# A change to a kernel

A Trainium2 kernel in raw Bass for eight cores. Each change is traced through the code before it is run; then its result is given, and at the end why.

## The inputs

From the reference program:

~~~python
D_MODEL = 1024
BATCH = 8
SEQ = 2048
DEPTH = 4
DEC_BATCH = 128
DEC_SEQ = 4
PAST_LEN = 16384
PAGE_SIZE = 128
N_AB = (DEPTH + 1) // 2
N_C = DEPTH // 2
D_POOL = D_MODEL // 2
POOL_WINDOWS = (2, 4, 8, 16)
N_POOL_GROUPS = len(POOL_WINDOWS)
POOL_GROUP = D_POOL // N_POOL_GROUPS
POOL_HIST = max(POOL_WINDOWS) - 1
D_GMLP = D_MODEL // 2
GMLP_CHUNK = 128
H_GMLP = 4
GMLP_HEAD = D_GMLP // H_GMLP
D_IN_AB = D_POOL + 2 * D_GMLP
D_MIX_AB = D_POOL + D_GMLP
D_CONV = D_MODEL
CONV_WIDTH = 31
CONV_HIST = CONV_WIDTH - 1
D_FF = 4 * D_MODEL
EPS = 1e-6
kernel_name = 'pool_gmlp_conformer_hybrid_step'
def setup_inputs(seed: int = 0) -> dict:
    key = jax.random.key(seed)
    ks = jax.random.split(key, 24)
    f32 = jnp.float32
    def nrm(k, shape, s):
        return s * jax.random.normal(k, shape, f32)
    return {
        'x_prompt': nrm(ks[0], (BATCH, SEQ, D_MODEL), 1.0),
        'x_sample': nrm(ks[1], (DEC_BATCH, DEC_SEQ, D_MODEL), 1.0),
        'state_pool': nrm(ks[2], (N_AB, DEC_BATCH, POOL_HIST, D_POOL), 1.0),
        'state_conv': nrm(ks[3], (N_C, DEC_BATCH, CONV_HIST, D_CONV), 0.5),
        'norm_mix': 1.0 + nrm(ks[4], (DEPTH, D_MODEL), 0.02),
        'norm_ffn': 1.0 + nrm(ks[5], (DEPTH, D_MODEL), 0.02),
        'norm_final': 1.0 + nrm(ks[6], (D_MODEL,), 0.02),
        'ab_w_in': nrm(ks[7], (N_AB, D_MODEL, D_IN_AB), D_MODEL ** -0.5),
        'ab_pool_w': nrm(ks[8], (N_AB, N_POOL_GROUPS, POOL_GROUP, POOL_GROUP), POOL_GROUP ** -0.5),
        'ab_pool_scale': 1.0 + nrm(ks[9], (N_AB, D_POOL), 0.02),
        'ab_ln_g': 1.0 + nrm(ks[10], (N_AB, D_GMLP), 0.02),
        'ab_ln_b': nrm(ks[11], (N_AB, D_GMLP), 0.02),
        'ab_ws': nrm(ks[12], (N_AB, H_GMLP, GMLP_CHUNK, GMLP_CHUNK), GMLP_CHUNK ** -0.5),
        'ab_bs': 1.0 + nrm(ks[13], (N_AB, H_GMLP, GMLP_CHUNK), 0.02),
        'ab_w_out': nrm(ks[14], (N_AB, D_MIX_AB, D_MODEL), D_MIX_AB ** -0.5),
        'c_w_pw1': nrm(ks[15], (N_C, D_MODEL, 2 * D_CONV), D_MODEL ** -0.5),
        'c_w_dw': nrm(ks[16], (N_C, CONV_WIDTH, D_CONV), CONV_WIDTH ** -0.5),
        'c_b_dw': nrm(ks[17], (N_C, D_CONV), 0.02),
        'c_ln_g': 1.0 + nrm(ks[18], (N_C, D_CONV), 0.02),
        'c_ln_b': nrm(ks[19], (N_C, D_CONV), 0.02),
        'c_w_pw2': nrm(ks[20], (N_C, D_CONV, D_MODEL), D_CONV ** -0.5),
        'ffn_w1': nrm(ks[21], (DEPTH, D_MODEL, D_FF), D_MODEL ** -0.5),
        'ffn_w2': nrm(ks[22], (DEPTH, D_FF, D_MODEL), D_FF ** -0.5),
    }
~~~

## The kernel

This version passes the check below. Parts that the changes do not touch are left out, as marked.

~~~python
import numpy as np
import concourse.bass as bass
import concourse.mybir as mybir
from concourse.bass_utils import run_bass_kernel_spmd
F32 = mybir.dt.float32
BF16 = mybir.dt.bfloat16
U8 = mybir.dt.uint8
AF = mybir.ActivationFunctionType
ALU = mybir.AluOpType
NCORES = 8
D = 1024
SEQ = 2048
NS = 64
NSEQ = 16
NTOK = SEQ + NS
DEPTH = 4
EPS = 1e-6
CW = 31
PAGE = 8192
NB = 64
# ... lines 21 to 27 stand in the diff
PC_NFIN = 64
PC_PSCALE = 72
PC_BDW = 80
PC_CLG = 208
# ... lines 32 to 41 left out
    def up(self, key, by=1):
        self.n += by
        self.points[key] = self.n
        return self.sem, by
    def at(self, key):
        return self.sem, self.points.get(key, 0) if self.points.get("counting") else self.points[key]
# ... lines 48 to 51 left out
    def wait_ge(self, sem, val):
        if val > self.seen.get(sem.name, 0):
            self.seen[sem.name] = val
            self.e.wait_ge(sem, val)
# ... lines 56 to 58 left out
        self.of = {}
        self.freed = {}
    def take(self, key, freed, b=None):
# ... lines 62 to 64 left out
        before = self.freed.get(b)
        self.freed[b] = freed
        self.of[key] = b
# ... lines 68 to 72 left out
def write_program(tables):
# ... lines 74 to 98 left out
    w_pw2_d = din("c_w_pw2", [2, D, D])
# ... lines 100 to 109 left out
    PE, ACT, DVE, POOL, SP = (Engine(e) for e in (nc.tensor, nc.scalar, nc.vector, nc.gpsimd, nc.sync))
    def signal(name):
        return Signal(nc, name, tables.setdefault(name, {"counting": True}))
    d_const, d_blk = signal("d_const"), signal("d_blk")
    d_x = [signal("d_x%d" % i) for i in range(6)]
    d_abp, d_ws, d_hist, d_st, d_gv, d_old = (signal(n) for n in ("d_abp", "d_ws", "d_hist", "d_st", "d_gv", "d_old"))
    d_lnbc = signal("d_lnbc")
    d_w = [[signal("d_w%d_%d" % (s, j)) for j in range(2)] for s in range(4)]
    d_hc, d_shs, d_gl, d_pw2, d_sos = (signal(n) for n in ("d_hc", "d_shs", "d_gl", "d_pw2", "d_sos"))
    d_wP = [signal("d_wP%d" % j) for j in range(2)]
    d_sh = [[signal("d_sh%d_%d" % (c, j)) for j in range(2)] for c in range(8)]
    d_ev = [signal("d_ev%d" % j) for j in range(NEV)]
    d_y = signal("d_y")
    ssum = signal("ssum")
    hacc, oacc = signal("hacc"), signal("oacc")
    vacc, aacc, uacc, macc, gacc, pacc, rsum = (signal(n) for n in ("vacc", "aacc", "uacc", "macc", "gacc", "pacc", "rsum"))
    sacc, cacc, conv, lsum, csum = (signal(n) for n in ("sacc", "cacc", "conv", "lsum", "csum"))
    squared, logged, rooted = signal("squared"), signal("logged"), signal("rooted")
    relued, vgelu, acopied, ugelu, vlog, vroot, pmixed = (
# ... lines 129 to 134 stand in the diff
    halo, summed, zeroed = signal("halo"), signal("summed"), signal("zeroed")
    def sb(name, shape, dt=F32):
        return nc.alloc_sbuf_tensor(name, list(shape), dt)
    X = sb("X", [128, 8, NTOK])
    A = sb("A", [128, 8 * NTOK], BF16)
    Av = A[:].rearrange("p (c t) -> p c t", t=NTOK)
    ring = sb("ring", [128, 4, PAGE], BF16)
    pcols = sb("pcols_sb", [128, PC_N])
# ... lines 143 to 151 stand in the diff
    def wview(off, shape, dt):
        n = int(np.prod(shape)) * (4 if dt == F32 else 2)
        assert off % 4 == 0 and off + n <= WORKB, (off, n)
        ap = work[:, off:off + n].bitcast(dt)
        if len(shape) == 2:
            return ap.rearrange("p (a b) -> p a b", b=shape[1])
        if len(shape) == 3:
            return ap.rearrange("p (a b c) -> p a b c", b=shape[1], c=shape[2])
        return ap
    def rview(s, off, k, n):
        return ring[:, s, off:off + k * n].rearrange("p (k n) -> p k n", n=n)
    def pc(col):
        return pcols[:, col:col + 1]
    hids = [wview(20480 + 8192 * j, [8, 512], BF16) for j in range(2)]
    rbs = [wview(36864 + 2048 * j, [512], F32) for j in range(2)]
    Cst = wview(0, [4, 128], F32)
    wmT, wmTs = wview(2048, [4, 128], BF16), wview(3072, [4, 64], BF16)[0:64]
    invcnt = wview(3584, [4, 16], F32)
    zb = wview(3840, [4, 512], BF16)
    maskT, bdmask = wview(3840, [128], F32), wview(4352, [64], F32)[0:64]
    u_s, tmp_s = wview(5888, [4, NS], F32), wview(6912, [4, NS], F32)
    a_ext, as_ext = wview(7936, [4, 15 + 512], F32), wview(7936, [4, NSEQ, 19], F32)
    a_cmp = wview(16368, [4, NS], F32)
    vf = wview(17392, [4, 512], F32)
    lng_bc, lnb_bc = vf[:, 1, :], vf[:, 2, :]
    pbufs = [wview(25584 + 2108 * j, [527], F32) for j in range(2)]
    tmp = wview(29800, [512], F32)
    u = wview(31848, [4, 512], F32)
# ... lines 180 to 198 stand in the diff
    stage = ring[:, 2:4, :].rearrange("p a (c q s) -> p (a c) q s", q=8, s=SEQ // 8)
    Dv = ring[:].rearrange("p a n -> p (a n)").bitcast(F32).rearrange("p (c q s) -> p c q s", q=8, s=SEQ // 8)
    VA, U, OUT = 1, 2, 3
    PW1 = (0, 1)
# ... lines 203 to 208 left out
    def ps_mean(t):
        return 4 + 2 * (t % 2)
# ... lines 211 to 249 left out
    def x_ready(key, half=1):
# ... lines 251 to 258 left out
    def oct_(ap):
        return ap.rearrange("p (s q) -> p q s", q=8)
    def by8(ap):
        return ap.rearrange("p (q s) -> p q s", q=8)
    def smp(ap):
        return ap.rearrange("p (c t) -> p c t", t=NS)
    def cv(c, t):
        return Dv[:, c, :, 64 * t:64 * t + 64]
    def conv_landed(eng, l, blk):
        for j in range(NEV):
            eng.wait_ge(*d_ev[j].at((l, max(b for b in range(blk + 1) if b % NEV == j))))
    def last_x(l, t):
        return ("o", l - 1, 3, t, 7)
    def sp_program():
# ... lines 273 to 275 left out
        SP.e.dma_start(out=pcols[:], in_=pcols_d).then_inc(*d_const.up("pcols", 16))
# ... lines 277 to 299 left out
            SP.wait_ge(*d_st.at((l, "s")))
        for l in (1, 3):
            SP.wait_ge(*d_gl.at((l, "p")))
        SP.wait_ge(*d_old.at(3))
    def sp_ab_params(l):
        i = l // 2
        if l > 0:
            SP.wait_ge(*csum.at(("p", l - 1, 3, 7)))
        for dst, src in ((Cst, bs_d[i].partition_broadcast(128)), (maskT, maskT_d), (bdmask, bdmask_d),
                         (invcnt, invcnt_d)):
            SP.e.dma_start(out=dst, in_=src).then_inc(*d_abp.up(l, 16))
    def sp_ab(l):
        i = l // 2
        SP.e.dma_start(out=nps_old[i], in_=sp_tm[i, :, 4:15, :]).then_inc(*d_old.up(l, 16))
        SP.wait_ge(*vnorm.at((l, 3, 3)))
        SP.e.dma_start(out=lng_bc, in_=lng_d[i].partition_broadcast(128)).then_inc(*d_lnbc.up(l, 16))
        SP.e.dma_start(out=lnb_bc, in_=lnb_d[i].partition_broadcast(128)).then_inc(*d_lnbc.up(l, 16))
# ... lines 317 to 327 left out
        SP.e.dma_start(out=nps_new[i].rearrange("(c p) t -> p c t", p=128), in_=a_cmp).then_inc(*d_st.up((l, "s"), 16))
        SP.wait_ge(*vnorm.at((l, 4, "gv")))
        SP.e.dma_start(out=gv[i], in_=vf[:NS, 0, :]).then_inc(*d_gv.up(l, 16))
    def sp_c(l):
        i = l // 2
        SP.e.dma_start(out=ncs_old[i], in_=sc_tm[i, :, 4:30, :]).then_inc(*d_old.up(l, 16))
        SP.wait_ge(*glu.at((l, 4, 7)))
        SP.e.dma_start(out=ncs_new[i], in_=gl).then_inc(*d_gl.up((l, "s"), 16))
        SP.wait_ge(*stgs.at(l))
        SP.wait_ge(*zeroed.at((l, "new")))
        with nc.allow_non_contiguous_dma(reason="16 new columns"):
            for q in range(4):
                for ii in range(8):
                    SP.e.dma_start(out=gsP[q:128:8, ii:NB:8, 4, :],
                                   in_=stg_s[16 * ii:16 * ii + 16, :, q, :]).then_inc(*d_shs.up(l, 16))
        for c in range(8):
            shuffle_in(SP, 0, l, c, 0, NSH)
        SP.wait_ge(*glu.at((l, "new", 7)))
        with nc.allow_non_contiguous_dma(reason="small state rows"):
            SP.e.dma_start(out=ncp[i], in_=gl[:, :, 0:32]).then_inc(*d_gl.up((l, "p"), 16))
        for blk in range(NB):
# ... lines 349 to 356 left out
            SP.e.dma_start(out=Dv[16 * ii:16 * ii + 16, c, :, :], in_=evs[blk % NEV]).then_inc(*d_ev[blk % NEV].up((l, blk), 16))
# ... lines 358 to 363 left out
    def load(page, j, key, dst, src):
        POOL.e.dma_start(out=dst, in_=src).then_inc(*d_w[page][j].up(key, 16))
# ... lines 366 to 386 left out
    def pool_program():
# ... lines 388 to 394 left out
        POOL.e.dma_start(out=blk8[:], in_=blk8_d.rearrange("p (c r) -> p c r", r=8)).then_inc(*d_blk.up("blk", 16))
        for l in range(DEPTH):
            (pool_ab if l % 2 == 0 else pool_c)(l)
            if l % 2 == 0:
# ... lines 399 to 403 left out
                POOL.wait_ge(*pacc.at(("p", l, 4, 7)))
                load_w2(l, 1)
            else:
                POOL.wait_ge(*silued.at((l, 3, 3)))
                load_w1(l, 0)
                POOL.wait_ge(*silued.at((l, 3, 5)))
                load_w2(l, 0)
                POOL.wait_ge(*silued.at((l, 3, 7)))
# ... lines 412 to 415 left out
            for q in (2, 3):
                POOL.wait_ge(*hacc.at((l, q - 2, 4, 7)))
                load_w1(l, q)
                POOL.wait_ge(*oacc.at(("o", l, q - 2, 4, 7)))
                load_w2(l, q)
            if l + 1 < DEPTH:
# ... lines 422 to 427 left out
                POOL.wait_ge(*oacc.at(("o", l, 2, 4, 7)))
                if l % 2 == 0:
                    load_pw1(l + 1, 1)
                else:
                    load_u(l + 1)
                    POOL.wait_ge(*hacc.at((l, 3, 4, 7)))
                    load_out(l + 1)
                    POOL.wait_ge(*oacc.at(("o", l, 3, 4, 7)))
                    load_w1(l + 1, 0)
    def pool_ws(l):
        i = l // 2
        if l > 0:
            POOL.wait_ge(*csum.at(("p", l - 1, 3, 7)))
        POOL.e.dma_start(out=wmT, in_=wsT_d[i].rearrange("h s t -> s h t")).then_inc(*d_ws.up(l, 16))
        POOL.e.dma_start(out=wmTs, in_=wsTs_d[i].rearrange("h s t -> s h t")).then_inc(*d_ws.up(l, 16))
    def pool_ab(l):
        if l > 0:
            POOL.wait_ge(*csum.at(("p", l - 1, 3, 7)))
        POOL.e.memset(a_ext[:, :, 0:15], 0.0).then_inc(*halo.up((l, 0)))
        for T in range(5):
            if T < 4:
                POOL.wait_ge(*halo.at((l, T)))
            else:
                POOL.wait_ge(*d_hist.at(l))
            for g in range(4):
# ... lines 453 to 459 left out
                else:
                    cur, L = as_ext[:, g], 19
                    fin, *bufs = [b[:, 0:NSEQ * 19].rearrange("p (s l) -> p s l", l=19)
# ... lines 463 to 478 left out
    def shuffle_in(eng, j, l, c, i0, i1):
        eng.wait_ge(*glu.at((l, 3, c)))
# ... lines 481 to 483 left out
    def load_wP(l, c):
        POOL.e.dma_start(out=wPs[c % 2], in_=wP_d[l // 2, :, 8 * c:8 * c + 8, :]).then_inc(*d_wP[c % 2].up((l, c), 16))
    def pool_c(l):
        i = l // 2
        POOL.wait_ge(*oacc.at(("o", l - 1, 3, 4, 7)))
        POOL.wait_ge(*hid.at((l - 1, 3, 4, 7)))
        POOL.wait_ge(*d_gv.at(l - 1))
        POOL.e.memset(gsP[:, :, 4, :], 0.0).then_inc(*zeroed.up((l, "new")))
        POOL.e.memset(gluP[:, :, 0:HALO], 0.0).then_inc(*zeroed.up((l, "halo")))
        POOL.e.dma_start(out=gsP[:, :, 0:4, :], in_=scP[i]).then_inc(*d_hc.up(l, 16))
        load_wP(l, 0)
        load_wP(l, 1)
# ... lines 496 to 505 stand in the diff
        pe_norm(("a", 0, 0))
        for l in range(DEPTH):
            (pe_ab if l % 2 == 0 else pe_c)(l)
            pe_ffn(l)
    def pe_take(key, sig, point, b=None):
        b, before = banks.take(key, (sig, point), b)
        if before:
            PE.wait_ge(*before[0].at(before[1]))
        return b
    def pe_norm(key):
        n = TILES[key[2]].n
        b = pe_take(("n",) + key, logged, key)
        PE.wait_ge(*added.at(key))
        PE.e.matmul(psum[:, b, :n], lhsT=ones_b[:], rhs=norm_dst(key)[:, 0, :], start=True, stop=True).then_inc(*ssum.up(key))
    def mm8(out, lhs, rhs):
        for k in range(8):
            ins = PE.e.matmul(out, lhsT=lhs(k), rhs=rhs(k), start=(k == 0), stop=(k == 7), skip_group_check=True)
        return ins
    def pe_project(acc, key, w, ti):
        t = TILES[ti]
        for o in range(8):
            if ti < 4 or o == 0:
                b = pe_take(key + (o if ti < 4 else 7,), xnew, key + (o if ti < 4 else 7,))
            cols = psum[:, b, :] if ti < 4 else smp(psum[:, b, :])[:, o, :]
            ins = mm8(cols, lambda k: w[:, k, o * 128:(o + 1) * 128], lambda k: Av[:, k, t.x0:t.x0 + t.n])
            if ti < 4 or o == 7:
                ins.then_inc(*acc.up(key + (o,)))
    def pe_ffn(l):
        def hidden(q, ti):
            t, p, key = TILES[ti], w1_page(l, q), ffn_norm(l, q, ti)
            w1 = rview(p, 0, 8, 1024)
            for j in range(8):
# ... lines 538 to 548 left out
                ins = mm8(cols, lambda k: w1[:, k, j * 128:(j + 1) * 128], lambda k: Av[:, k, t.x0:t.x0 + t.n])
                if ti < 4 or j == 7:
                    ins.then_inc(*hacc.up((l, q, ti, j)))
        def outer(q, ti, key=None):
# ... lines 553 to 557 left out
            for o in range(8):
# ... lines 559 to 564 left out
                ins = mm8(cols, lambda k: w2[:, k, o * 128:(o + 1) * 128], lambda k: hb[:, k, :t.n])
                if ti < 4 or o == 7:
                    ins.then_inc(*oacc.up(point))
# ... lines 568 to 580 left out
    def pe_ab_gate(l, T):
        PE.wait_ge(*vnorm.at((l, T, 3 if T < 4 else "z")))
        for hd in range(4):
            if T < 4:
                b = pe_take(("g", l, T, hd), gpart, (l, T, hd))
                for k2 in range(4):
                    ins = PE.e.matmul(psum[:, b, 128 * k2:128 * k2 + 128], lhsT=zb[:, k2, hd * 128:(hd + 1) * 128],
                                      rhs=wmT[:, hd, :], start=(k2 == 0), stop=(k2 == 3), skip_group_check=True)
                ins.then_inc(*gacc.up((l, T, hd)))
# ... lines 590 to 592 left out
            ins = PE.e.matmul(smp(psum[:, b, :])[:, hd, :], lhsT=zb[:NS, 0, hd * 128:(hd + 1) * 128], rhs=wmTs[:, hd, :],
                              start=(hd == 0), stop=(hd == 3), skip_group_check=True)
            if hd == 3:
                ins.then_inc(*gacc.up((l, 4, 3)))
    def pe_ab_mix(l, T):
        t, pw = TILES[T], rview(U, 4096, 4, 128)
        PE.wait_ge(*d_w[U][1].at((l, "u")))
        for g in range(4):
# ... lines 601 to 603 left out
            ins = PE.e.matmul(psum[:, b, :] if T < 4 else smp(psum[:, b, :])[:, g, :], lhsT=pw[:, g, :],
                              rhs=Av[:, g, t.x0:t.x0 + t.n], start=True, stop=True, skip_group_check=True)
            ins.then_inc(*macc.up((l, T, g)))
    def pe_ab(l):
        w_v, w_a, w_u = rview(VA, 0, 8, 512), rview(VA, 4096, 8, 512), rview(U, 0, 8, 512)
        def four(acc, name, freed, T, w, mix=False):
            t = TILES[T]
            for c in range(4):
                if mix and c == 2 and T < 4:
                    pe_ab_mix(l, T - 1)
                if T < 4:
                    b = pe_take((name, l, T, c), freed, (l, T, c))
                elif c == 0:
                    b = pe_take((name, l, 4, 3), freed, (l, "cmp") if freed is acopied else (l, 4, 3))
                cols = psum[:, b, :] if T < 4 else smp(psum[:, b, :])[:, c, :]
                ins = mm8(cols, lambda k: w[:, k, c * 128:(c + 1) * 128], lambda k: Av[:, k, t.x0:t.x0 + t.n])
                if T < 4 or c == 3:
                    ins.then_inc(*acc.up((l, T, c)))
            if mix and T == 4:
                pe_ab_mix(l, 3)
        def proj(ti, key=None):
# ... lines 625 to 630 left out
        for T in range(5):
# ... lines 632 to 656 left out
    def pe_c(l):
        w_c, w_s = rview(PW1[0], 0, 8, D), rview(PW1[1], 0, 8, D)
        for ti in MIXT:
            t, h = TILES[ti], norm_dst(("c", l, ti))
            for c in range(8):
                if ti in C_NORM and c == 5:
                    pe_norm(("c", l, C_NORM[ti]))
                if ti < 4:
                    b1 = pe_take(("c", l, ti, c), glu, (l, ti, c) if ti < 3 else (l, "new", c))
                    b2 = pe_take(("s", l, ti, c), sigm, (l, ti, c))
                elif c == 0:
                    b1 = pe_take(("c", l, 4, 7), glu, (l, 4, 7))
                    b2 = pe_take(("s", l, 4, 7), sigm, (l, 4, 7))
# ... lines 670 to 674 left out
                ins = mm8(o2, lambda k: w_s[:, k, c * 128:(c + 1) * 128], lambda k: h[:, k, :])
                if ti < 4 or c == 7:
                    ins.then_inc(*sacc.up((l, ti, c)))
                ins = mm8(o1, lambda k: w_c[:, k, c * 128:(c + 1) * 128], lambda k: h[:, k, :])
                if ti < 4 or c == 7:
                    ins.then_inc(*cacc.up((l, ti, c)))
# ... lines 681 to 687 stand in the diff
                            skip_group_check=True)
                PE.wait_ge(*convsq.at((l, t, c)))
                PE.e.matmul(psum[:, ps_sq(t), :], lhsT=mean_b[:], rhs=sqb[t % 2], start=(c == 0), stop=(c == 7),
                            skip_group_check=True).then_inc(*lsum.up((l, t, c)))
        PE.wait_ge(*zeroed.at((l, "halo")))
        PE.wait_ge(*d_hc.at(l))
        PE.wait_ge(*d_shs.at(l))
        for blk in range(NB):
            c = blk // 8
            if blk % 8 == 0:
                PE.wait_ge(*d_sh[c][0].at((l, NSH - 1)))
                PE.wait_ge(*d_sh[c][1].at((l, 7)))
            if blk % 2 == 0:
                b = pe_take(("cv", l, blk // 2), convw, (l, blk + 1), blk // 2 % 3)
# ... lines 702 to 708 stand in the diff
            for d in range(ND):
# ... lines 710 to 746 stand in the diff
        act_squares(("a", 0, 0), 0)
        act_squares(("a", 0, 0), 1)
        act_root(("a", 0, 0))
        for l in range(DEPTH):
# ... lines 751 to 762 left out
    def act_log(key):
        n = TILES[key[2]].n
        ACT.wait_ge(*ssum.at(key))
        if key in norm_before:
            ACT.wait_ge(*normed.at(norm_before[key] + (7,)))
        ACT.e.activation(out=norm_rt(key)[:, :n], in_=psum[:, banks.of[("n",) + key], :n], func=AF.Ln, scale=1.0 / D,
                         bias=eps_t[:, 0:1]).then_inc(*logged.up(key))
    def act_exp(key):
        ACT.wait_ge(*logged.at(key))
        ACT.e.activation(out=norm_rt(key), in_=norm_rt(key), func=AF.Exp, scale=-0.5).then_inc(*rooted.up(key))
# ... lines 773 to 777 left out
        for n, (q, ti, j) in enumerate(evictions):
# ... lines 779 to 803 left out
    def act_ab_mix(l, T):
        t = TILES[T]
        for g in range(4):
            ACT.wait_ge(*macc.at((l, T, g)))
            ps = psum[:, banks.of["m", l, T, g], :] if T < 4 else smp(psum[:, banks.of["m", l, 4, 3], :])[:, g, :]
            ACT.e.activation(out=Av[:, g, t.x0:t.x0 + t.n], in_=ps, func=AF.Identity, scale=pc(PC_PSCALE + l // 2 * 4 + g)
                             ).then_inc(*pmixed.up((l, T, g)))
    def act_ab(l):
        ACT.wait_ge(*d_const.at("pcols"))
        def gelu_u(T):
            for c in range(4) if T < 4 else [3]:
# ... lines 815 to 819 left out
                if T < 4:
                    out, ps = u[:, c, :], psum[:, banks.of["u", l, T, c], :]
                else:
                    out, ps = u_s, smp(psum[:, banks.of["u", l, 4, 3], :])[:, 0:4, :]
                ACT.e.activation(out=out, in_=ps, func=AF.Gelu).then_inc(*ugelu.up((l, T, c)))
        for T in range(5):
# ... lines 826 to 837 left out
            if T == 4:
# ... lines 839 to 842 left out
                ps = smp(psum[:, banks.of["a", l, 4, 3], :])[:, 0:4, :]
                ACT.e.activation(out=as_ext[:, :, :, 15:19], in_=ps.rearrange("p c (s j) -> p c s j", j=4), func=AF.Copy
                                 ).then_inc(*acopied.up((l, 4)))
                ACT.e.activation(out=a_cmp, in_=ps, func=AF.Copy).then_inc(*acopied.up((l, "cmp")))
# ... lines 847 to 871 left out
    def act_c(l):
        i = l // 2
        n = 0
        for ti in MIXT:
            for c in range(8) if ti < 4 else [7]:
# ... lines 877 to 884 left out
                if n >= 2:
                    ACT.wait_ge(*glu.at(gates[n - 2]))
                ps, sg = psum[:, banks.of["s", l, ti, c], :], sgs[n % 2]
                ACT.e.activation(out=by8(sg) if ti < 4 else sg, in_=oct_(ps) if ti < 4 else ps, func=AF.Sigmoid
                                 ).then_inc(*sigm.up((l, ti, c)))
                gates = (gates if n else []) + [(l, ti, c) if ti < 3 or ti == 4 else (l, "new", c)]
# ... lines 891 to 893 left out
            if ti == 4:
                ACT.wait_ge(*glu.at((l, 4, 7)))
                ACT.e.activation(out=stg_s, in_=gl.rearrange("p c (s q) -> p c q s", q=4), func=AF.Copy
                                 ).then_inc(*stgs.up(l))
        def squares(c, pair):
            for t in pair:
                if c or t >= 2:
                    ACT.wait_ge(*lsum.at((l, t, c - 1) if c else (l, t - 2, 7)))
                ACT.e.activation(out=by8(sqb[t % 2]), in_=cv(c, t), func=AF.Square).then_inc(*convsq.up((l, t, c)))
        for blk in range(NB):
            ACT.wait_ge(*conv.at((l, blk | 1)))
# ... lines 905 to 915 stand in the diff
        squares(7, (0, 1))
# ... lines 917 to 923 stand in the diff
                ACT.wait_ge(*cstat.at((l, t)))
                ACT.e.activation(out=rs[t % 2], in_=rs[t % 2], func=AF.Ln, bias=eps_t[:, 0:1]).then_inc(*clog.up((l, t)))
            for t in tiles:
# ... lines 927 to 938 stand in the diff
            squares(c, (2, 3))
# ... lines 940 to 967 stand in the diff
    def dve_program():
        DVE.e.memset(ones_b[:], 1.0).then_inc(*ready.up("ones"))
        DVE.e.memset(mean_b[:], 1.0 / D).then_inc(*ready.up("mean"))
        DVE.e.memset(eps_t[:], EPS).then_inc(*ready.up("eps"))
        dve_add_chunks(("a", 0, 0))
# ... lines 973 to 979 left out
    def dve_ws(l):
        DVE.wait_ge(*d_abp.at(l))
        DVE.wait_ge(*d_ws.at(l))
        DVE.e.tensor_tensor(out=wmT, in0=wmT, in1=maskT.unsqueeze(1).to_broadcast([128, 4, 128]), op=ALU.mult
                            ).then_inc(*ready.up(("wmT", l)))
        DVE.e.tensor_tensor(out=wmTs, in0=wmTs, in1=bdmask.unsqueeze(1).to_broadcast([64, 4, 64]), op=ALU.mult
                            ).then_inc(*ready.up(("ws", l)))
    def dve_add_chunks(key):
        sq = norm_dst(key)
        DVE.wait_ge(*squared.at(key + (8,)))
        for w in (4, 2, 1):
            if w < 4:
                DVE.wait_ge(*added.at(key + (2 * w,)))
            DVE.e.tensor_tensor(out=sq[:, 0:w, :], in0=sq[:, 0:w, :], in1=sq[:, w:2 * w, :], op=ALU.add
                                ).then_inc(*added.up(key + (w,) if w > 1 else key))
    def dve_apply(key, c):
# ... lines 996 to 1000 left out
        DVE.e.scalar_tensor_tensor(out=out, in0=x, scalar=pc(norm_gain(key) + c), in1=r, op0=ALU.mult, op1=ALU.mult
                                   ).then_inc(*normed.up(key + (c,)))
    def dve_add(sig, key, ti):
        t, o = TILES[ti], key[-1]
        DVE.wait_ge(*sig.at(key))
        ps = psum[:, banks.of[key], :]
        if ti < 4:
# ... lines 1008 to 1013 stand in the diff
            if q == 0:
                DVE.wait_ge(*xnew.at(("p", l, ti, 7)))
# ... lines 1016 to 1024 stand in the diff
                t, key = TILES[ti], ffn_norm(l, q, ti)
                hb = hids[(5 * q + ti) % 2]
                for j in range(8) if ti < 4 else [7]:
                    DVE.wait_ge(*relued.at((l, q, ti, j)))
                    if q or ti > 1:
                        m = 5 * q + ti - 2
                        DVE.wait_ge(*oacc.at(("o", l, m // 5, m % 5, 7)))
                    DVE.e.tensor_tensor(out=hb[:, j, :] if ti < 4 else hb[:, :, :NS],
                                        in0=psum[:, banks.of["h", l, q, ti, j], :] if ti < 4 else smp(psum[:, banks.of["h", l, q, ti, j], :]),
                                        in1=rbs[n % 2] if ti < 4 else smp(rbs[n % 2]), op=ALU.mult).then_inc(*hid.up((l, q, ti, j)))
# ... lines 1035 to 1059 left out
    def dve_ab_gate(l, T):
        i, t = l // 2, TILES[T]
        for hd in range(4):
            DVE.wait_ge(*gacc.at((l, T, hd if T < 4 else 3)))
            DVE.wait_ge(*ready.at(("cst", l)))
            if T < 4:
                ps, cst, out = psum[:, banks.of["g", l, T, hd], :].rearrange("p (k t) -> p k t", t=128), Cst[:, hd, :], tmp
                cst, out = cst.unsqueeze(1).to_broadcast([128, 4, 128]), tmp.rearrange("p (k t) -> p k t", t=128)
                to, uu = tmp, u[:, hd, :]
            else:
                ps = smp(psum[:, banks.of["g", l, 4, 3], :])[:, hd, :].rearrange("p (s j) -> p s j", j=4)
# ... lines 1071 to 1083 left out
    def dve_ab_pooled(l, T):
        t = TILES[T]
        DVE.wait_ge(*uacc.at((l, T, 3)))
        for g in range(4):
# ... lines 1088 to 1090 left out
            if T == 4:
                fin = fin[:, 0:NSEQ * 19].rearrange("p (s l) -> p s l", l=19)
                DVE.e.scalar_tensor_tensor(out=po.rearrange("p (s j) -> p s j", j=4), in0=fin[:, :, 15:19],
                                           scalar=1.0 / (2 << g), in1=as_ext[:, g, :, 15:19], op0=ALU.mult,
                                           op1=ALU.subtract).then_inc(*pooledr.up((l, T, g)))
                continue
            DVE.e.scalar_tensor_tensor(out=po, in0=fin[:, 15:527], scalar=1.0 / (2 << g), in1=a_ext[:, g, 15:527],
                                       op0=ALU.mult, op1=ALU.subtract
                                       ).then_inc(*pooledr.up((l, T, g, "mean") if T == 0 else (l, T, g)))
            if T == 0:
                DVE.wait_ge(*pooledr.at((l, 0, g, "mean")))
# ... lines 1102 to 1106 left out
    def dve_ab(l):
        i = l // 2
        for T in range(5):
# ... lines 1110 to 1123 left out
            for k2 in range(ns):
                if T:
                    DVE.wait_ge(*gacc.at((l, T - 1, 3)))
                DVE.e.tensor_scalar(out=zb[:m, k2, :], in0=vf[:m, k2, :], scalar1=mv[:m, k2, 0:1], scalar2=vr[:m, k2:k2 + 1],
                                    op0=ALU.subtract, op1=ALU.mult).then_inc(*vnorm.up((l, T, k2) if T < 4 else (l, T, "z")))
            if T == 4:
                DVE.wait_ge(*d_lnbc.at(l))
                DVE.e.scalar_tensor_tensor(out=vf[:m, 0, :], in0=vf[:m, 0, :], scalar=mv[:m, 0, 0:1], in1=lng_bc[:m, :],
                                           op0=ALU.subtract, op1=ALU.mult).then_inc(*vnorm.up((l, 4, "g")))
                DVE.wait_ge(*vnorm.at((l, 4, "g")))
                DVE.e.scalar_tensor_tensor(out=vf[:m, 0, :], in0=vf[:m, 0, :], scalar=vr[:m, 0:1], in1=lnb_bc[:m, :],
                                           op0=ALU.mult, op1=ALU.add).then_inc(*vnorm.up((l, 4, "gv")))
                dve_add_chunks(keys[0])
# ... lines 1137 to 1147 stand in the diff
                DVE.wait_ge(*d_abp.at(l))
                for hd in range(4):
                    DVE.e.scalar_tensor_tensor(out=Cst[:, hd, :], in0=psum[:, banks.of["rs", l], 128 * hd:128 * hd + 128],
                                               scalar=pc(PC_GLB + 4 * i + hd), in1=Cst[:, hd, :], op0=ALU.mult, op1=ALU.add
# ... lines 1152 to 1154 left out
    def dve_c(l):
        i = l // 2
        DVE.wait_ge(*oacc.at(("o", l - 1, 3, 4, 7)))
        n = 0
        for ti in MIXT:
            for c in range(8) if ti < 4 else [7]:
# ... lines 1161 to 1168 left out
                ps, sg = psum[:, banks.of["c", l, ti, c], :], sgs[n % 2]
                n += 1
                if ti == 4:
                    DVE.e.tensor_tensor(out=gl, in0=smp(ps), in1=smp(sg), op=ALU.mult).then_inc(*glu.up((l, 4, c)))
                    continue
                DVE.e.tensor_tensor(out=stage[:, c, :, 64 * ti:64 * ti + 64], in0=oct_(ps), in1=by8(sg), op=ALU.mult
                                    ).then_inc(*glu.up((l, ti, c)))
                if ti == 3:
                    if c == 0:
                        DVE.wait_ge(*d_gl.at((l, "s")))
                        DVE.wait_ge(*stgs.at(l))
# ... lines 1180 to 1191 stand in the diff
            for t in pair:
                if c or t >= 2:
                    DVE.wait_ge(*lsum.at((l, t, c - 1) if c else (l, t - 2, 7)))
# ... lines 1195 to 1200 stand in the diff
                                in1=b.unsqueeze(2).to_broadcast([128, 32, NSEQ]), op=ALU.add
# ... lines 1202 to 1213 stand in the diff
        copies(7, (0, 1))
        def variance(t):
            DVE.wait_ge(*meansq.at((l, t)))
# ... lines 1217 to 1267 stand in the diff
        DVE.e.tensor_tensor(out=rs_s, in0=psum[:, b, NS:2 * NS], in1=rs_s, op=ALU.subtract
                            ).then_inc(*cstat.up((l, "s", "var")))
        DVE.e.tensor_tensor(out=Ds, in0=Ds, in1=psum[:, b, 0:NS].unsqueeze(1).to_broadcast([128, 8, NS]), op=ALU.subtract
                            ).then_inc(*cstat.up((l, "s", "sub")))
        DVE.wait_ge(*croot.at((l, "s")))
# ... lines 1273 to 1285 stand in the diff
    pool_program()
    sp_program()
    for t in tables.values():
        t["counting"] = False
# ... lines 1290 to 1378 left out
~~~

## The check

Each version is built for the chip and then run in the instruction-level simulator with its race detector on. The run must end, and the outputs must be finite and agree with the reference within bounds. A version can fail by a data race, a semaphore race, a deadlock, NaN or inf, wrong values, a read of memory that it has not written, or a refusal by the build. The simulator fills memory that was never written with NaN and refuses most reads of bytes that still belong to an earlier tile.

## Change 1, to the kernel above

~~~diff
--- before.py
+++ after.py
@@ -21,7 +21,7 @@
 ND = 5
 HALO = 4
 GC = HALO + SEQ // 8
-NEV = 5
+NEV = 7
 NSH = 5
 PC_NMIX = 0
 PC_NFFN = 32
@@ -129,6 +129,7 @@
         signal(n) for n in ("relued", "vgelu", "acopied", "ugelu", "vlog", "vroot", "pmixed"))
     sigm, stgs, convw, convsq, meansq, silued, clog, croot = (
         signal(n) for n in ("sigm", "stgs", "convw", "convsq", "meansq", "silued", "clog", "croot"))
+    warmed = signal("warmed")
     ready, added, normed, hid, xnew = (signal(n) for n in ("ready", "added", "normed", "hid", "xnew"))
     vstat, vnorm, pooledr, gpart, gated = (signal(n) for n in ("vstat", "vnorm", "pooledr", "gpart", "gated"))
     glu, built, cvcopy, cstat, cnorm, csamp = (signal(n) for n in ("glu", "built", "cvcopy", "cstat", "cnorm", "csamp"))
@@ -143,9 +144,9 @@
     ones_b = sb("ones_b", [128, 128], BF16)
     mean_b = sb("mean_b", [128, 128], BF16)
     blk8 = sb("blk8_sb", [128, 16, 8], BF16)
-    eps_t = sb("eps_t", [128, 1])
+    eps_t, warm = sb("eps_t", [128, 1]), sb("warm", [128, 1])
     n_rt, s_rt = sb("n_rt", [128, 512]), sb("s_rt", [128, NS])
-    WORKB = 41728
+    WORKB = 40960
     work = sb("work", [128, WORKB], U8)
     psum = nc.alloc_psum_tensor("psum", [128, 8, 512], F32)
     banks = Banks()
@@ -180,19 +181,18 @@
     st6, mv, vr = wview(40040, [4, 6], F32), wview(40136, [4, 2], F32), wview(40168, [4], F32)
     fbufs = [ring[:, 2, 4608 + 1054 * j:5662 + 1054 * j].bitcast(F32) for j in range(3)] + [pbufs[1]]
     hs = [wview(8192 * j, [8, 512], BF16) for j in range(2)]
-    hs_s = wview(26624, [8, NS], BF16)
     pw2 = wview(0, [8, D], BF16)
     gluP = A[:, 0:NB * GC].rearrange("p (b s) -> p b s", s=GC)
     gsP = wview(16384, [NB, ND, NSEQ], BF16)
-    sgs = [wview(27648 + 2048 * j, [512], F32) for j in range(2)]
-    stg_s = wview(31744, [8, 4, NSEQ], BF16)
-    gl = wview(33792, [8, NS], F32)
+    gl, hs_s = wview(26624, [8, NS], F32), wview(28672, [8, NS], BF16)
+    stg_s = wview(29696, [8, 4, NSEQ], BF16)
+    sgs = [wview(30720 + 2048 * j, [512], F32) for j in range(2)]
     csv = wview(26624, [NB, NSEQ], F32)
-    evs = [wview(30720 + 1024 * j, [256], F32) for j in range(NEV)]
-    sqb = [wview(35840 + 1024 * j, [512], BF16) for j in range(2)]
+    evs = [wview(off + 1024 * j, [256], F32) for off, n in ((30720, 3), (12288, 4)) for j in range(n)]
+    sqb = [wview(33792 + 1024 * j, [512], BF16) for j in range(2)]
     cvb = [n_rt[:, 256 * j:256 * j + 256].bitcast(BF16) for j in range(2)]
-    dgs = [wview(37888 + 1280 * j, [ND, 128], BF16) for j in range(2)]
-    wPs = [wview(40448 + 640 * j, [8, ND * 8], BF16) for j in range(2)]
+    dgs = [wview(35840 + 1280 * j, [ND, 128], BF16) for j in range(3)]
+    wPs = [wview(39680 + 640 * j, [8, ND * 8], BF16) for j in range(2)]
     rs = [wview(16384 + 2048 * j, [512], F32) for j in range(2)]
     Ds, rs_s = wview(20480, [8, NS], F32), wview(24576, [NS], F32)
     cvb_s, sqb_s = wview(22528, [8, NS], BF16), wview(23552, [8, NS], BF16)
@@ -496,10 +496,13 @@
         for c in range(8):
             shuffle_in(POOL, 1, l, c, NSH, 8)
         POOL.wait_ge(*cacc.at((l, 3, 7)))
-        POOL.e.dma_start(out=pw2, in_=w_pw2_d[i].rearrange("(kc p) n -> p kc n", p=128)).then_inc(*d_pw2.up(l, 16))
+        pw2_v = w_pw2_d[i].rearrange("(kc p) n -> p kc n", p=128)
+        POOL.e.dma_start(out=pw2[:, 0:6, :], in_=pw2_v[:, 0:6, :]).then_inc(*d_pw2.up((l, 0), 16))
         for c in range(2, 8):
             POOL.wait_ge(*built.at((l, 8 * c - 9)))
             load_wP(l, c)
+        conv_landed(POOL, l, NB - 1)
+        POOL.e.dma_start(out=pw2[:, 6:8, :], in_=pw2_v[:, 6:8, :]).then_inc(*d_pw2.up((l, 1), 16))
     def pe_program():
         PE.wait_ge(*ready.at("ones"))
         PE.wait_ge(*ready.at("mean"))
@@ -681,7 +684,7 @@
         def sums(c, pair):
             for t in pair:
                 if c == 0:
-                    pe_take(("lm", l, t), cnorm, (l, t, 1, "mean"), ps_mean(t))
+                    pe_take(("lm", l, t), cnorm, (l, t, 3, "mean"), ps_mean(t))
                     pe_take(("lq", l, t), cstat, (l, t), ps_sq(t))
                 PE.wait_ge(*cvcopy.at((l, t, c)))
                 PE.e.matmul(psum[:, ps_mean(t), :], lhsT=mean_b[:], rhs=cvb[t % 2], start=(c == 0), stop=(c == 7),
@@ -702,7 +705,7 @@
             if blk % 32 == 0:
                 pe_take(("cs", l, blk // 32), csamp, (l, "in", blk // 32), PSS)
             PE.wait_ge(*built.at((l, blk)))
-            dg = dgs[blk % 2]
+            dg = dgs[blk % 3]
             for d in range(ND):
                 PE.e.matmul(psum[:, b, 256 * (blk % 2):256 * (blk % 2) + 256], lhsT=dg[:, d, :],
                             rhs=gluP[:, blk, HALO - d:GC - d], start=(d == 0), stop=(d == ND - 1), skip_group_check=True)
@@ -710,37 +713,42 @@
                 ins = PE.e.matmul(psum[:, PSS, 16 * (blk % 32):16 * (blk % 32) + 16], lhsT=dg[:, d, :],
                                   rhs=gsP[:, blk, 4 - d, :], start=(d == 0), stop=(d == ND - 1), skip_group_check=True)
             ins.then_inc(*conv.up((l, blk)))
-            if blk % 8 == 5 and c:
-                sums(c - 1, (0, 1))
+            if blk % 8 == 1 and c > 1:
+                sums(c - 2, (0, 1))
+        sums(6, (0, 1))
         sums(7, (0, 1))
-        def group(t, o, b):
-            pe_take(("p", l, t, o), xnew, ("p", l, t, o), b)
-            mm8(psum[:, b, :], lambda k: pw2[:, k, o * 128:(o + 1) * 128],
-                lambda k: Av[:, k, 512 * t:512 * t + 512]).then_inc(*csum.up(("p", l, t, o)))
-        PE.wait_ge(*d_pw2.at(l))
-        PE.wait_ge(*silued.at((l, 0, 7)))
+        def group(t, o, b=None):
+            b = pe_take(("p", l, t, o), xnew, ("p", l, t, o), b)
+            for k in range(8):
+                if o == 0:
+                    PE.wait_ge(*silued.at((l, t, k)))
+                    PE.wait_ge(*d_pw2.at((l, k // 6)))
+                ins = PE.e.matmul(psum[:, b, :], lhsT=pw2[:, k, o * 128:(o + 1) * 128],
+                                  rhs=Av[:, k, 512 * t:512 * t + 512], start=(k == 0), stop=(k == 7), skip_group_check=True)
+            ins.then_inc(*csum.up(("p", l, t, o)))
         for o in range(8):
             group(0, o, o % 4)
             sums(o, (2, 3))
-        PE.wait_ge(*silued.at((l, 1, 7)))
         for o in range(8):
             group(1, o, o % 4)
         banks.n = 0
-        pe_norm(("f", l, 0))
-        b = pe_take(("ls", l), cstat, (l, "s", "sub"))
-        PE.wait_ge(*cvcopy.at((l, "s")))
-        PE.wait_ge(*convsq.at((l, "s")))
-        for x, src in ((0, cvb_s), (1, sqb_s)):
-            for c in range(8):
-                ins = PE.e.matmul(psum[:, b, NS * x:NS * x + NS], lhsT=mean_b[:], rhs=src[:, c, :], start=(c == 0),
-                                  stop=(c == 7), skip_group_check=True)
-        ins.then_inc(*lsum.up((l, "s")))
-        PE.wait_ge(*silued.at((l, 2, 7)))
-        pe_project(csum, ("p", l, 2), pw2, 2)
+        for o in range(8):
+            if o == 4:
+                b = pe_take(("ls", l), cstat, (l, "s", "sub"))
+                PE.wait_ge(*cvcopy.at((l, "s")))
+                PE.wait_ge(*convsq.at((l, "s")))
+                for x, src in ((0, cvb_s), (1, sqb_s)):
+                    for c in range(8):
+                        ins = PE.e.matmul(psum[:, b, NS * x:NS * x + NS], lhsT=mean_b[:], rhs=src[:, c, :], start=(c == 0),
+                                          stop=(c == 7), skip_group_check=True)
+                ins.then_inc(*lsum.up((l, "s")))
+            if o == 7:
+                pe_norm(("f", l, 0))
+            group(2, o)
+        for o in range(8):
+            group(3, o)
         PE.wait_ge(*silued.at((l, 4, 7)))
         pe_project(csum, ("p", l, 4), pw2, 4)
-        PE.wait_ge(*silued.at((l, 3, 7)))
-        pe_project(csum, ("p", l, 3), pw2, 3)
         pe_norm(("f", l, 1))
     def act_program():
         ACT.wait_ge(*ready.at("eps"))
@@ -905,11 +913,10 @@
             if blk >= NEV:
                 ACT.wait_ge(*d_ev[blk % NEV].at((l, blk - NEV)))
             else:
-                ACT.wait_ge(*d_gl.at((l, "p")))
-                ACT.wait_ge(*d_shs.at(l))
+                ACT.wait_ge(*glu.at((l, "new", 7)))
             ACT.e.activation(out=evs[blk % NEV], in_=psum[:, banks.of["cv", l, blk // 2], 256 * (blk % 2):256 * (blk % 2) + 256],
                              func=AF.Identity, bias=pc(PC_BDW + i * NB + blk)).then_inc(*convw.up((l, blk)))
-            if blk % 8 == 3 and blk > 8:
+            if blk % 8 == 7 and blk > 8:
                 conv_landed(ACT, l, blk // 8 * 8 - 1)
                 squares(blk // 8 - 1, (0, 1))
         conv_landed(ACT, l, NB - 1)
@@ -917,7 +924,7 @@
         def mean_square(t):
             ACT.wait_ge(*lsum.at((l, t, 7)))
             if t >= 2:
-                ACT.wait_ge(*cnorm.at((l, t - 2, 1)))
+                ACT.wait_ge(*cnorm.at((l, t - 2, 3)))
             ACT.e.activation(out=rs[t % 2], in_=psum[:, ps_mean(t), :], func=AF.Square).then_inc(*meansq.up((l, t)))
         def roots(tiles):
             for t in tiles:
@@ -927,12 +934,19 @@
                 ACT.wait_ge(*clog.at((l, t)))
                 ACT.e.activation(out=rs[t % 2], in_=rs[t % 2], func=AF.Exp, scale=-0.5).then_inc(*croot.up((l, t)))
         def silu(t, c):
-            ACT.wait_ge(*cnorm.at((l, t, c // 4)))
-            ACT.e.activation(out=oct_(Av[:, c, 512 * t:512 * t + 512]), in_=cv(c, t), func=AF.Silu,
+            ACT.wait_ge(*cnorm.at((l, t, c // 2)))
+            ACT.e.activation(out=by8(Av[:, c, 512 * t:512 * t + 512]), in_=cv(c, t), func=AF.Silu,
                              scale=pc(PC_CLG + 8 * i + c), bias=pc(PC_CLB + 8 * i + c)).then_inc(*silued.up((l, t, c)))
+        def preload(func, key):
+            if len(key) > 1:
+                ACT.wait_ge(*warmed.at(key[1]))
+            ACT.e.activation(out=warm[:], in_=eps_t[:], func=func).then_inc(*warmed.up(key[0]))
+        preload(AF.Ln, [(l, "ln")] + ([(l - 2, "silu")] if l > 1 else []))
         mean_square(0)
+        roots((0,))
         mean_square(1)
-        roots((0, 1))
+        roots((1,))
+        preload(AF.Silu, [(l, "silu"), (l, "ln")])
         for c in range(8):
             silu(0, c)
         for c in range(8):
@@ -940,28 +954,27 @@
             silu(1, c)
         mean_square(2)
         mean_square(3)
+        roots((2, 3))
+        for c in range(8):
+            silu(2, c)
         ACT.wait_ge(*d_sos.at(l))
         ACT.e.activation(out=sqb_s, in_=Ds, func=AF.Square).then_inc(*convsq.up((l, "s")))
         act_squares(("f", l, 0), 0)
         act_squares(("f", l, 0), 1)
-        roots((2, 3))
-        for c in range(8):
-            silu(2, c)
         for c in range(8):
             silu(3, c)
         ACT.wait_ge(*lsum.at((l, "s")))
         b = banks.of["ls", l]
         ACT.e.activation(out=rs_s, in_=psum[:, b, 0:NS], func=AF.Square).then_inc(*meansq.up((l, "s")))
-        act_log(("f", l, 0))
         ACT.wait_ge(*cstat.at((l, "s", "var")))
         ACT.e.activation(out=rs_s, in_=rs_s, func=AF.Ln, bias=eps_t[:, 0:1]).then_inc(*clog.up((l, "s")))
-        act_exp(("f", l, 0))
+        act_log(("f", l, 0))
         ACT.wait_ge(*clog.at((l, "s")))
         ACT.e.activation(out=rs_s, in_=rs_s, func=AF.Exp, scale=-0.5).then_inc(*croot.up((l, "s")))
+        act_exp(("f", l, 0))
         for c in range(8):
             ACT.wait_ge(*cnorm.at((l, "s")))
-            ACT.e.activation(out=Av[:, c, SEQ:NTOK].rearrange("p (s q) -> p q s", q=4),
-                             in_=Ds[:, c, :].rearrange("p (q s) -> p q s", q=4), func=AF.Silu,
+            ACT.e.activation(out=Av[:, c, SEQ:NTOK], in_=Ds[:, c, :], func=AF.Silu,
                              scale=pc(PC_CLG + 8 * i + c), bias=pc(PC_CLB + 8 * i + c)).then_inc(*silued.up((l, 4, c)))
         act_squares(("f", l, 1), 0)
         act_squares(("f", l, 1), 1)
@@ -1008,6 +1021,10 @@
             x = X[:, o, t.x0:t.x0 + t.n]
         else:
             x, ps = X[:, :, t.x0:t.x0 + t.n], smp(ps)
+        if sig is csum:
+            q = 8 if ti < 4 else 4
+            x = x.rearrange("p (s q) -> p s q", q=q) if ti < 4 else x.rearrange("p c (s q) -> p c s q", q=q)
+            ps = ps.rearrange("p (q s) -> p s q", q=q) if ti < 4 else ps.rearrange("p c (q s) -> p c s q", q=q)
         DVE.e.tensor_tensor(out=x, in0=ps, in1=x, op=ALU.add).then_inc(*xnew.up(key))
     def dve_ffn(l):
         def outer(q, ti, key=None):
@@ -1016,9 +1033,9 @@
             else:
                 DVE.wait_ge(*xnew.at(("o", l, q - 1, ti, 7)))
             for o in range(8) if ti < 4 else [7]:
-                dve_add(oacc, ("o", l, q, ti, o), ti)
                 if key:
                     dve_apply(key, o)
+                dve_add(oacc, ("o", l, q, ti, o), ti)
         n = 0
         for q in range(4):
             for ti in range(5):
@@ -1137,11 +1154,11 @@
             if T and l:
                 DVE.wait_ge(*xnew.at(last_x(l, T - 1)))
             for o in range(8):
-                if T:
-                    dve_add(pacc, ("p", l, T - 1, o), T - 1)
                 if T < 4:
                     for key in keys:
                         dve_apply(key, o)
+                if T:
+                    dve_add(pacc, ("p", l, T - 1, o), T - 1)
             dve_ab_pooled(l, T)
             if T == 0:
                 DVE.wait_ge(*rsum.at(l))
@@ -1180,12 +1197,12 @@
                     DVE.e.tensor_tensor(out=by8(gl[:, c, 0:32]), in0=oct_(ps)[:, :, 60:64], in1=by8(sg)[:, :, 60:64],
                                         op=ALU.mult).then_inc(*glu.up((l, "new", c)))
         def build(blk):
-            if blk >= 2:
-                DVE.wait_ge(*conv.at((l, blk - 2)))
+            if blk >= 3:
+                DVE.wait_ge(*conv.at((l, blk - 3)))
             c = blk // 8
             DVE.wait_ge(*d_wP[c % 2].at((l, c)))
             w = wPs[c % 2][:, blk % 8, :].rearrange("p (d r) -> p d r", r=8)
-            DVE.e.tensor_tensor(out=dgs[blk % 2].rearrange("p d (c r) -> p d c r", r=8),
+            DVE.e.tensor_tensor(out=dgs[blk % 3].rearrange("p d (c r) -> p d c r", r=8),
                                 in0=blk8[:].unsqueeze(1).to_broadcast([128, ND, 16, 8]),
                                 in1=w.unsqueeze(2).to_broadcast([128, ND, 16, 8]), op=ALU.mult).then_inc(*built.up((l, blk)))
         def copies(c, pair):
@@ -1195,6 +1212,8 @@
                 DVE.e.tensor_copy(by8(cvb[t % 2]), cv(c, t)).then_inc(*cvcopy.up((l, t, c)))
         def sample_in(half):
             DVE.wait_ge(*conv.at((l, 32 * half + 31)))
+            DVE.wait_ge(*d_gl.at((l, "p")))
+            DVE.wait_ge(*d_shs.at(l))
             b = pcols[:, PC_BDW + i * NB + 32 * half:PC_BDW + i * NB + 32 * half + 32]
             DVE.e.tensor_tensor(out=csv[:, 32 * half:32 * half + 32, :],
                                 in0=psum[:, PSS, :].rearrange("p (b s) -> p b s", s=NSEQ),
@@ -1202,12 +1221,13 @@
                                 ).then_inc(*csamp.up((l, "in", half)))
         DVE.wait_ge(*d_blk.at("blk"))
         build(0)
+        build(1)
         for blk in range(NB):
-            if blk + 1 < NB:
-                build(blk + 1)
+            if blk + 2 < NB:
+                build(blk + 2)
             if blk == 32:
                 sample_in(0)
-            if blk % 8 == 3 and blk > 8:
+            if blk % 8 == 7 and blk > 8:
                 conv_landed(DVE, l, blk // 8 * 8 - 1)
                 copies(blk // 8 - 1, (0, 1))
         conv_landed(DVE, l, NB - 1)
@@ -1217,51 +1237,55 @@
             DVE.wait_ge(*lsum.at((l, t, 7)))
             DVE.e.tensor_tensor(out=rs[t % 2], in0=psum[:, ps_sq(t), :], in1=rs[t % 2], op=ALU.subtract
                                 ).then_inc(*cstat.up((l, t)))
-        def four(g, t):
-            return Dv[:, 4 * g:4 * g + 4, :, 64 * t:64 * t + 64]
+        def two(g, t):
+            return Dv[:, 2 * g:2 * g + 2, :, 64 * t:64 * t + 64]
         def minus_mean(t, g):
-            DVE.e.tensor_tensor(out=four(g, t), in0=four(g, t),
-                                in1=by8(psum[:, ps_mean(t), :]).unsqueeze(1).to_broadcast([128, 4, 8, 64]), op=ALU.subtract
+            DVE.e.tensor_tensor(out=two(g, t), in0=two(g, t),
+                                in1=by8(psum[:, ps_mean(t), :]).unsqueeze(1).to_broadcast([128, 2, 8, 64]), op=ALU.subtract
                                 ).then_inc(*cnorm.up((l, t, g, "mean")))
         def times_root(t, g):
             DVE.wait_ge(*croot.at((l, t)))
             DVE.wait_ge(*cnorm.at((l, t, g, "mean")))
-            DVE.e.tensor_tensor(out=four(g, t), in0=four(g, t),
-                                in1=by8(rs[t % 2]).unsqueeze(1).to_broadcast([128, 4, 8, 64]), op=ALU.mult
+            DVE.e.tensor_tensor(out=two(g, t), in0=two(g, t),
+                                in1=by8(rs[t % 2]).unsqueeze(1).to_broadcast([128, 2, 8, 64]), op=ALU.mult
                                 ).then_inc(*cnorm.up((l, t, g)))
         def add(t, o):
             dve_add(csum, ("p", l, t, o), t)
         variance(0)
-        variance(1)
         minus_mean(0, 0)
         minus_mean(0, 1)
         times_root(0, 0)
+        minus_mean(0, 2)
         times_root(0, 1)
+        minus_mean(0, 3)
+        times_root(0, 2)
+        times_root(0, 3)
+        variance(1)
         sample_in(1)
-        minus_mean(1, 0)
-        minus_mean(1, 1)
-        times_root(1, 0)
-        times_root(1, 1)
+        for g in range(4):
+            minus_mean(1, g)
+        for g in range(4):
+            times_root(1, g)
         for o in range(8):
             copies(o, (2, 3))
             add(0, o)
         variance(2)
         variance(3)
-        for g in range(2):
+        for g in range(4):
             minus_mean(2, g)
-            add(1, 2 * g)
-            add(1, 2 * g + 1)
+            add(1, g)
+        for g in range(4):
+            times_root(2, g)
+            add(1, g + 4)
         DVE.wait_ge(*d_sos.at(l))
         DVE.e.tensor_copy(cvb_s, Ds).then_inc(*cvcopy.up((l, "s")))
-        for g in range(2):
-            times_root(2, g)
-            add(1, 2 * g + 4)
-            add(1, 2 * g + 5)
+        for g in range(4):
+            minus_mean(3, g)
+        for g in range(4):
+            times_root(3, g)
         dve_add_chunks(("f", l, 0))
-        for g in range(2):
-            minus_mean(3, g)
-        for g in range(2):
-            times_root(3, g)
+        for o in range(8):
+            add(2, o)
         b = banks.of["ls", l]
         DVE.wait_ge(*meansq.at((l, "s")))
         DVE.wait_ge(*lsum.at((l, "s")))
@@ -1273,13 +1297,11 @@
         DVE.wait_ge(*cstat.at((l, "s", "sub")))
         DVE.e.tensor_tensor(out=Ds, in0=Ds, in1=rs_s.unsqueeze(1).to_broadcast([128, 8, NS]), op=ALU.mult
                             ).then_inc(*cnorm.up((l, "s")))
+        dve_add_chunks(("f", l, 1))
         for o in range(8):
-            add(2, o)
             dve_apply(("f", l, 0), o)
-        dve_add_chunks(("f", l, 1))
+            add(3, o)
         add(4, 7)
-        for o in range(8):
-            add(3, o)
     pe_program()
     act_program()
     dve_program()
~~~

### Trace

1. Hunks in order.
- `NEV` 5→7: evs slots, `d_ev` semaphores.
- New `warmed`, `warm`; `WORKB` 40960.
- Moves `gl`, `hs_s`, `stg_s`, `sgs`, `evs`, `sqb`, `wPs`; `dgs` gets three slots.
- POOL: pw2 load split in two, keys `(l, 0)` and `(l, 1)`.
- PE: mean banks freed at group 3, dg ring of 3, sums moved, `group` waits per k, tiles 2, 3, 4 in that order.
- ACT: evs wait, square points, silu layout, preload, roots order, sample silu.
- DVE: csum add permuted, apply before add, build two ahead, `sample_in` waits, `two` for `four`, new tail.

2. Work bytes. gsP is 16384 to 26624, gl to 28672, hs_s to 29696, stg_s to 30720, sgs to 34816. dgs is 35840 + 3·1280 = 39680, and wPs end at 40960 = `WORKB`. rbs also end at 40960; vr ends at 40184. Every printed view fits, and `warm` adds only 4 bytes.

3. evs 0 to 2 take 30720 to 33792, over sgs. evs 3 to 6 take 12288 to 16384, over hs[1]. Could ACT overwrite live data? For `blk < NEV` it waits `glu.at((l, "new", 7))`, so DVE has read sgs. It has also waited for conv, which PE issues after its last hs read; the Trainium skill (TensorE) says matmuls complete in program order. sqb at 33792 follows the same wait.

4. csv (26624 to 30720) overlays gl, hs_s and stg_s. The dropped ACT waits on `d_gl` "p" and `d_shs` reappear in `sample_in`, ahead of the csv write. hs_s now lies in hids[1], the last slot used by the FFN. Its squares need X of tile 4, whose final residual add follows the last oacc. The ACT line itself is left out.

5. evs ring: block 7 reuses slot 0 after `d_ev[0].at((l, 0))`. `conv_landed(…, 7)` finds slot 0 → 7 and slots 1 to 6 → 1 to 6. Block 14's DMA cannot start until ACT has waited for block 7's, so `d_ev` increments are ordered.

6. Build and sums. `build(3)` waits conv 0; `build(34)` waits conv 31, followed by `sample_in(0)`, which PE block 32 needs: no cycle. DVE copies chunk 0 at blk 15, having built 17; PE sums chunk 0 after block 17. Chunk 5 is summed at block 57, then 6 and 7 after the loop; squares and copies 6 come at 63. No cycle.

7. Permutation. silu writes Av as (q s). The add reads ps as `"p (q s) -> p s q"` against X as (s q), with q=8, and q=4 for samples. Ds is also (q s). The layouts agree, and the 4-D operands have three free dims like `two`.

8. Banks in the tail, from `banks.n = 0`: tile 2 o=0..3 on 0 to 3, "ls" on 4, o=4..6 on 5 to 7, norm on 0, o=7 on 1. Bank 6 needs cnorm (3,3,"mean"), which DVE issues before `add(2, …)`. Norm on bank 0 needs xnew (2,0), which DVE reaches after the squares of f0. Tile 3 o=2 needs "sub" on bank 4; DVE gives it after `add(2, 7)`. ACT's chain meansq, var, Ln, log, Exp matches DVE's. No deadlock.

9. `variance(1)` waits meansq 1, which ACT gives after `roots((0,))`; that needs only `variance(0)`. `mean_square(2)` waits cnorm (0,3), the last reader of rs[0]. These close.

10. Apply before add: norm_dst is already filled by the squares, and apply follows rooted, hence ssum, so PE has read it. PE's placement of some `pe_norm` calls is left out.

11. pw2 split. The first DMA fills bytes 0 to 12288, below evs 3; the second goes out after `conv_landed(POOL, l, NB - 1)`, so evs bytes are free. The data regions are safe.

12. Do the counts on `d_pw2` identify the DMA? At l=1 the first DMA brings 0 to 16, the second 16 to 32. PE waits `d_pw2.at((l, k // 6))`: 16 for k=0..5, 32 for k=6, 7. The second DMA's issue is gated by built and `d_ev`, never by `d_pw2`. POOL has no explicit wait for the first. The Trainium skill (DMA) warns that when two DMAs in flight share a semaphore, early engine increments of the later one can fill the earlier one's count, and asks for one semaphore per in-flight slot. A value of 16 can thus be met by a mix of both.

13. Does something order them indirectly? The wP loads go out on POOL between the two, and their full counts are waited for. The skill's strong-ordered writes would put the first pw2's increments ahead on each engine, if both use all 16. No semaphore edge states that order; a detector following semaphores would not see it. The printed code otherwise gives DMAs with separate waits separate semaphores or a wait between (`d_w` halves, `d_wP`, `d_ev`, `d_sh`).

14. Moved order: tile 4 used to precede tile 3, so csum ("p",l,3,7) was the last read of pw2. Now `pe_project(csum, ("p", l, 4), pw2, 4)` follows it. `sp_ab_params(2)` still waits only `csum.at(("p", l - 1, 3, 7))` and then writes Cst (0 to 2048) and maskT (3840). `pool_ws` does likewise with wmT at 2048. These bytes are pw2 chunks 0 and 1, which PE still reads for tile 4. That is a data race, unless left-out SP and POOL lines wait for something later.

15. preload: `warmed` is chained (1,"ln"), (1,"silu"), (3,"ln"), and eps_t was set earlier. Closes.

16. Weighing: two faults stand. The shared `d_pw2` count is met first, at layer 1's first pw2 group, before tile 4 is projected. The Cst overwrite of pw2 comes at that layer's end. The forecast is a semaphore race on `d_pw2`; should the detector accept queue order there, the data race on pw2 would follow.

Verdict before the run: it fails with a semaphore race (chance of passing: 5 in 100).

### Result

The version failed with a data race.

~~~text
RaceCondition: Single-core race (core 0)
READ(work) without proper synchronization with prior op WRITE(work) that updates d_abp to 80, but this READ only waited on d_abp >= 64. The prior op is SDMA packets on HWDGE queue of SP (qSPDynamicHW) engines 0,1,2,3,4,5,6,7,8,9,10,11,12,13,14,15 (#192 on engine 0).
Prior Instruction I-26149 :  SP DMACopy out=[dt.float32@work_set:[[10240, 128], [1, 512]]] in=[dt.float32@ab_bs_set+512:[[0, 128], [1, 512]]] queue=qSPDynamicHW mode=Copy oob_is_err=True cce_op=AluOpType.bypass single_packet=False ant_dge_precooked=True  update:S[d_abp]+=16
Current Instruction I-5886 :  PE Matmult out=[dt.float32@psum_set+1024:[[4096, 128], [1, 64]]] in=[dt.bfloat16@A_set+2048:[[16896, 128], [1, 64]], dt.bfloat16@work_set:[[20480, 128], [1, 128]]] start_tensor_calc=True stop_tensor_calc=False tile_size=(128, 128) tile_position=(0, 0) 
~~~

## Trying a fix

Step 14 found this fault. The WRITE that takes `d_abp` to 80 is the first of layer 2's four `sp_ab_params` DMAs (layer 0 left 64), Cst from ab_bs. The READ is PE's tile 4 product at layer 1, A column 2048, pw2 chunk 0. Both POOL waits get the same new point.

~~~diff
--- before.py
+++ after.py
@@ -305,5 +305,5 @@
         i = l // 2
         if l > 0:
-            SP.wait_ge(*csum.at(("p", l - 1, 3, 7)))
+            SP.wait_ge(*csum.at(("p", l - 1, 4, 7)))
         for dst, src in ((Cst, bs_d[i].partition_broadcast(128)), (maskT, maskT_d), (bdmask, bdmask_d),
                          (invcnt, invcnt_d)):
@@ -438,10 +438,10 @@
         i = l // 2
         if l > 0:
-            POOL.wait_ge(*csum.at(("p", l - 1, 3, 7)))
+            POOL.wait_ge(*csum.at(("p", l - 1, 4, 7)))
         POOL.e.dma_start(out=wmT, in_=wsT_d[i].rearrange("h s t -> s h t")).then_inc(*d_ws.up(l, 16))
         POOL.e.dma_start(out=wmTs, in_=wsTs_d[i].rearrange("h s t -> s h t")).then_inc(*d_ws.up(l, 16))
     def pool_ab(l):
         if l > 0:
-            POOL.wait_ge(*csum.at(("p", l - 1, 3, 7)))
+            POOL.wait_ge(*csum.at(("p", l - 1, 4, 7)))
         POOL.e.memset(a_ext[:, :, 0:15], 0.0).then_inc(*halo.up((l, 0)))
         for T in range(5):
~~~

`csum` at tile 4 follows PE's last pw2 matmul, so all three writers are ordered after it. That count needs nothing SP or POOL issues behind these waits, so no deadlock is expected, and no space or count changes. PE had already passed both `d_pw2` waits of layer 1 without a report, which speaks against a semaphore race there. Layer 1's feed-forward part, layers 2 and 3 and the output values are still untested, and left-out lines may hide another use of the old order. Chance of passing: 77 in 100.

The patched version passed the check.

The report and the pass together bear out that SP has to wait for tile 4's last `pw2` read, and no other fault stops the check; the patched version was not run on a chip. The patch cures the fault. That POOL has to wait too follows from the code, since the run did not test the two POOL hunks alone. The forecast's "no deadlock is expected" rested partly on left-out call sites; the run bears it out.

## Why change 1 failed

The rule comes from the code: a buffer's next writer must be ordered after every earlier read of the bytes it overwrites, here by a wait on `csum`. `csum` counts in PE order, and tile 3 was projected last before change 1, so the old wait covered tile 4's reads too. A chip could be harmed too (not run): engines synchronise only through semaphores, so bias values could replace weights.

The trace in hindsight. Step 14 found the failing pair, but step 16 ranked it second behind `d_pw2`. The weak place is step 13: it left open "if both use all 16" and assumed that a detector would object. The Trainium skill (DMA) states that all 16 engines post the increment on the GpSimd path whatever the shape, and that each such write lands after every earlier write from its engine.

`load_wP(l, 2)` follows the first `pw2` load on POOL. DVE's `d_wP[c % 2].at((l, c))` waits for its full count before block 16 is built. At c=4, `POOL.wait_ge(*built.at((l, 8 * c - 9)))` waits for block 23, well before the second `pw2` load. So the first load's 16 counts have landed by then, and the mix that step 12 concluded ("A value of 16 can thus be met by a mix of both") cannot occur. An increment that a wait did not count is safe when it is ordered after the increments that the wait counted. The patched version keeps both `d_pw2` loads unchanged.

Step 14 also undercounted. `maskT` (3840 to 4352) and `bdmask` (4352 to 4608) reach chunk 2 of `pw2`.

To carry over. When a change reorders the last readers of a buffer on one engine, check every wait that used the old last point of that counter, and where it guards a write to that buffer, make it cover the new last reader of the bytes written. Before ranking a shared DMA semaphore first, look for a later load on the same GpSimd queue, where all 16 engines post, whose full count is waited for in between.
